# A change to a kernel

A Trainium2 kernel in Tile. Each change is traced through the code before it is run; then its result is given, and at the end why.

## The inputs

From the reference program:

~~~python
D_MODEL = 2048
BATCH = 1
SEQ = 256
DEPTH = 2
HEAD_DIM = 128
MIX_WIDTH = D_MODEL
GDN_HEADS = MIX_WIDTH // (2 * HEAD_DIM)
GDN_WIDTH = GDN_HEADS * HEAD_DIM
LRU_WIDTH = MIX_WIDTH - GDN_WIDTH
LRU_BLOCK = HEAD_DIM
LRU_BLOCKS = LRU_WIDTH // LRU_BLOCK
FOX_HEADS = MIX_WIDTH // (2 * HEAD_DIM)
FOX_WIDTH = FOX_HEADS * HEAD_DIM
MOBA_HEADS = (MIX_WIDTH - FOX_WIDTH) // HEAD_DIM
MOBA_WIDTH = MOBA_HEADS * HEAD_DIM
CONV_WIDTH = 4
GDN_CHUNK = 64
LRU_C = 8.0
FOX_Q_BLOCK = 128
MOBA_BLOCK = 256
MOBA_TOPK = 3
MOBA_Q_CHUNK = 16
ROPE_THETA = 500000.0
ROPE_DIM = HEAD_DIM // 4
D_FF = ((8 * D_MODEL + 3 * 256 - 1) // (3 * 256)) * 256
NORM_EPS = 1e-6
N_EVEN = (DEPTH + 1) // 2
N_ODD = DEPTH // 2
AB_SIZES = (GDN_WIDTH, GDN_WIDTH, GDN_WIDTH, GDN_WIDTH, GDN_HEADS, GDN_HEADS, LRU_WIDTH, LRU_WIDTH)
AB_IN = 4 * GDN_WIDTH + 2 * GDN_HEADS + 2 * LRU_WIDTH
CD_SIZES = (FOX_WIDTH, FOX_WIDTH, FOX_WIDTH, FOX_HEADS, MOBA_WIDTH, MOBA_WIDTH, MOBA_WIDTH)
~~~

The reference program's inputs, by name, type and shape:

~~~text
x: float32 [1, 256, 2048]
ab_norm: float32 [1, 2048]
ab_w_in: float32 [1, 2048, 6160]
ab_conv_qkv: float32 [1, 4, 3072]
ab_a_log: float32 [1, 8]
ab_dt_bias: float32 [1, 8]
ab_out_norm: float32 [1, 128]
ab_lru_conv_w: float32 [1, 4, 1024]
ab_lru_conv_b: float32 [1, 1024]
ab_lru_wa: float32 [1, 8, 128, 128]
ab_lru_ba: float32 [1, 1024]
ab_lru_wx: float32 [1, 8, 128, 128]
ab_lru_bx: float32 [1, 1024]
ab_lru_lambda: float32 [1, 1024]
ab_w_out: float32 [1, 2048, 2048]
cd_norm: float32 [1, 2048]
cd_w_in: float32 [1, 2048, 6152]
cd_f_bias: float32 [1, 8]
cd_w_out: float32 [1, 2048, 2048]
ffn_norm: float32 [2, 2048]
ffn_w_gate: float32 [2, 2048, 5632]
ffn_w_up: float32 [2, 2048, 5632]
ffn_w_down: float32 [2, 5632, 2048]
final_norm: float32 [2048]
~~~

## The kernel

This version passes the check below. Parts that the changes do not touch are left out, as marked.

~~~python
import concourse.bass as bass
from concourse import mybir
from concourse.mybir import dt
F32, F32R, I32 = dt.float32, dt.float32r, dt.int32
AF = mybir.ActivationFunctionType
ALU = mybir.AluOpType
AX = mybir.AxisListType
PSUM = bass.MemoryType.PSUM
D = 2048
T = 256
NK = D // 128
NH = 8
FF = 5632
NJ = FF // 128
NB = FF // 512
EPS = 1e-6
SCALE = 128 ** -0.5
_COLS = [("n0", 16), ("n1", 16), ("n2", 16), ("n3", 16), ("cq", 96), ("cl", 32), ("clb", 8),
         ("lba", 8), ("lbx", 8), ("lam", 8), ("on", 1), ("alog", 8), ("dtb", 8), ("fb", 8)]
COL, _o = {}, 0
for _n, _w in _COLS:
    COL[_n] = (_o, _o + _w)
    _o += _w
NCOL = _o
_TABS = [("ident", 128), ("e16", 16), ("e8", 8), ("ones", 128), ("vm", 128), ("u", 128), ("mz", 128), ("mneg", 128), ("mb", 128),
         ("ml", 32), ("i16", 16), ("half", 2)]
TAB, _o = {}, 0
for _n, _w in _TABS:
    TAB[_n] = (_o, _o + _w)
    _o += _w
NTAB = _o
NTAB0 = 152
HB = 8
class Phase:
    def tile(self, *a, **k):
        return self.pool.tile(*a, **k)
def body(tc, A, out):
    nc = tc.nc
    PE, S, V, G = nc.tensor, nc.scalar, nc.vector, nc.gpsimd
    from contextlib import ExitStack
    es = ExitStack()
    pool = lambda name, bufs, **kw: es.enter_context(tc.tile_pool(name=name, bufs=bufs, **kw))
    cst = pool("cst", 1)
    res = pool("res", 1)
    wr = pool("wr", 3)
    wh = pool("wh", 4)
    wl = pool("wl", 3)
    acc = pool("acc", 4, space=PSUM)
    msp = pool("msp", 4, space=PSUM)
    mx, ogp = Phase(), Phase()
    loads, more = [0], []
    def phase(mixer):
        st = ExitStack()
        sub = lambda name, bufs: st.enter_context(tc.tile_pool(name=name, bufs=bufs))
        ogp.pool = sub("og" if mixer else "hid", 3 if mixer else 1)
        mx.pool = sub("mx" if mixer else "fx", 1)
        more[:] = [] if mixer else [1]
        loads[0] = -12
        return st
    def ms(shape, name):
        return msp.tile(shape, F32, tag="ms", name=name)
    h = res.tile([128, 2, D], F32, name="h")
    X = res.tile([128, NK, 2, T], F32R, name="X", tag="X")
    tab = cst.tile([128, NTAB], F32, name="tab")
    col = cst.tile([128, NCOL], F32, name="col")
    nc.sync.dma_start(col[:, 0:16], A["col"][:, 0:16])
    wz = h[:, 0, 0:256]
    V.memset(wz, 0.0)
    S.activation(wz[:, 0:1], wz[:, 1:2], AF.Copy)
    Pz = ms([128, 256], "Pz")
    for _ in range(6):
        PE.matmul(Pz, wz[:, 128:256], wz[:, 0:256], start=True, stop=True)
    tb = {n: tab[:, a:b] for n, (a, b) in TAB.items()}
    cl = {n: col[:, a:b] for n, (a, b) in COL.items()}
    def rsqrt(y, x, tmp):
        V.tensor_scalar(out=tmp.bitcast(I32), in0=x.bitcast(I32), scalar1=1, scalar2=None, op0=ALU.logical_shift_right)
        V.tensor_scalar(out=y.bitcast(I32), in0=tmp.bitcast(I32), scalar1=-1, scalar2=0x5F3759DF,
                        op0=ALU.mult, op1=ALU.add)
        for _ in range(3):
            V.tensor_tensor(out=tmp, in0=y, in1=y, op=ALU.mult)
            V.scalar_tensor_tensor(out=tmp, in0=tmp, scalar=-0.5, in1=x, op0=ALU.mult, op1=ALU.mult)
            V.scalar_tensor_tensor(out=y, in0=tmp, scalar=1.5, in1=y, op0=ALU.add, op1=ALU.mult)
    def log1p_exp_negabs(y, x, n, name):
        u = mx.tile([128, n], F32, name=name + "_u", tag="sm", bufs=12)
        z = mx.tile([128, n], F32, name=name + "_z", tag="sm", bufs=12)
        z2 = mx.tile([128, n], F32, name=name + "_z2", tag="sm", bufs=12)
        V.scalar_tensor_tensor(out=u, in0=x, scalar=-1.0, in1=x, op0=ALU.mult, op1=ALU.min)
# ... lines 88 to 91 left out
        V.tensor_tensor(out=z, in0=z, in1=u, op=ALU.mult)
        V.tensor_tensor(out=z2, in0=z, in1=z, op=ALU.mult)
        V.tensor_scalar(out=y, in0=z2, scalar1=2.0 / 19, scalar2=2.0 / 17, op0=ALU.mult, op1=ALU.add)
# ... lines 95 to 97 left out
        V.tensor_tensor(out=y, in0=y, in1=z, op=ALU.mult)
    tasks, done = [], set()
    count = [0]
    def start(gen, pace=2):
        if next(gen, tasks) is not tasks:
            tasks.append([count[0], gen, pace])
    def step(t):
        tasks.remove(t)
        if next(t[1], tasks) is not tasks:
            tasks.append([count[0], *t[1:]])
    def run(gen):
        while True:
            try:
                next(gen)
            except StopIteration as e:
                return e.value
    def need(what):
        while what not in done:
            step(tasks[0])
    def finish():
        while tasks:
            step(tasks[0])
    def tick():
        count[0] += 1
        n = 0
        for t in list(tasks):
            if count[0] - t[0] >= t[2] and n < 2:
                step(t)
                n += 1
    def load(src):
        loads[0] += 1
        if more and loads[0] > 0 and loads[0] % 4 == 0:
            raw = mx.tile([128, 1024], F32, name="raw4", tag="raw4", bufs=1)
        else:
            raw = wr.tile([128, 1024], F32, name="raw")
        nc.sync.dma_start(raw, src)
        return raw
    def split(raw):
        hi = wh.tile([128, 1024], F32R, name="whi")
        lo = wl.tile([128, 1024], F32R, name="wlo")
        S.copy(hi, raw)
        V.tensor_sub(lo, raw, hi.bitcast(F32))
        return hi, lo
    def unit(src):
        return split(load(src))
    def wstat(src, wide=False, mid=None):
        n = 2 if wide else 1
        P = acc.tile([128, n, T], F32, name="Pw", tag="acc")
        for u in range(2):
            hi, lo = (t.rearrange("p (k n) -> p k n", n=128) for t in unit(src[u]))
            for kk in range(8):
                k = 8 * u + kk
                if wide:
                    PE.matmul(P.rearrange("p a b -> p (a b)"), hi[:, kk], X[:, k].rearrange("p a b -> p (a b)"),
                              start=k == 0, stop=False)
                else:
                    PE.matmul(P[:, 0], hi[:, kk], X[:, k, 0], start=k == 0, stop=False)
                    PE.matmul(P[:, 0], hi[:, kk], X[:, k, 1], start=False, stop=False)
                PE.matmul(P[:, 0], lo[:, kk], X[:, k, 0], start=False, stop=k == NK - 1)
            if u == 1 and mid:
                mid()
            tick()
        return P if wide else P[:, 0]
    def first(srcs, w):
        xt = ogp.tile([128, NK, T], F32, name="xt", tag="og")
        Ps = [ms([128, T], "Pw") for _ in srcs]
        for q in range(4):
            ks, c = slice(4 * q, 4 * q + 4), slice(q % 2 * 512, q % 2 * 512 + 512)
            nc.sync.dma_start(xt[:, ks], A["xt"][:, ks])
            if q % 2 == 0:
                ws = [(wr.tile([128, 1024], F32, name="raw"), wh.tile([128, 1024], F32R, name="whi"),
                       wl.tile([128, 1024], F32R, name="wlo")) for _ in srcs]
            for i, (raw, _, _) in enumerate(ws):
                nc.sync.dma_start(raw[:, c], srcs[i][q // 2][:, c])
            if q == 0:
                nc.sync.dma_start(tab[:, 0:NTAB0], A["tab"][:, 0:NTAB0])
                nc.sync.dma_start(col[:, 16:], A["col"][:, 16:])
            for k in range(4 * q, 4 * q + 4):
                S.activation(X[:, k, 0], xt[:, k], AF.Copy, scale=w[:, k:k + 1])
                V.scalar_tensor_tensor(out=X[:, k, 1], in0=xt[:, k], scalar=w[:, k:k + 1], in1=X[:, k, 0].bitcast(F32),
                                       op0=ALU.mult, op1=ALU.subtract)
            for P, (raw, hi, lo) in zip(Ps, ws):
                S.copy(hi[:, c], raw[:, c])
                V.tensor_sub(lo[:, c], raw[:, c], hi[:, c].bitcast(F32))
                hi, lo = (t.rearrange("p (k n) -> p k n", n=128) for t in (hi, lo))
                for k in range(4 * q, 4 * q + 4):
                    PE.matmul(P, hi[:, k % 8], X[:, k, 0], start=k == 0, stop=False)
                    PE.matmul(P, hi[:, k % 8], X[:, k, 1], start=False, stop=False)
                    PE.matmul(P, lo[:, k % 8], X[:, k, 0], start=False, stop=k == NK - 1)
        return Ps
    def scaled(P, name, scale=1.0, tag="t1", bufs=5):
        a = mx.tile([128, T], F32, name=name, tag=tag, bufs=bufs)
        S.copy(a, P[:, 1])
        V.tensor_tensor(out=a, in0=P[:, 0], in1=a, op=ALU.add)
        if scale == 1.0:
            V.tensor_tensor(out=a, in0=a, in1=nrm["rb"], op=ALU.mult)
        else:
            V.scalar_tensor_tensor(out=a, in0=a, scalar=scale, in1=nrm["rb"], op0=ALU.mult, op1=ALU.mult)
        return a
    def xstat(xk, srcs, tail=0):
        Ps = [acc.tile([128, 512], F32, name=f"Px{t}", tag="acc") for t in range(2)]
        n = len(srcs) * 2
        held = []
        for u, src in enumerate(srcs):
            w = [t.rearrange("p (k n) -> p k n", n=512) for t in unit(src)]
            held.append((u, w))
            if u < len(srcs) - tail:
                todo, held = [(u, w, (0, 1))], []
            elif u < len(srcs) - 1:
                continue
            else:
                todo = [(*x, (t,)) for t in range(2) for x in held]
            for u1, (hi, lo), tt in todo:
                for kk in range(2):
                    k = 2 * u1 + kk
                    x = xk(k)
                    for t in tt:
                        ts = slice(t * 128, (t + 1) * 128)
                        PE.matmul(Ps[t], x[:, 0, ts], hi[:, kk], start=k == 0, stop=False)
                        PE.matmul(Ps[t], x[:, 0, ts], lo[:, kk], start=False, stop=False)
                        PE.matmul(Ps[t], x[:, 1, ts], hi[:, kk], start=False, stop=k == n - 1)
            tick()
        return Ps
    ssp = res.tile([128, 2, 4], F32, name="ssp")
    nrm = {}
    def sumsq(g, *ts):
        for t in ts or range(2):
            j = mx.tile([128, 512], F32, name="junk", tag="t2", bufs=4)
            S.activation(j, h[:, t, g * 512:(g + 1) * 512], AF.Square, accum_out=ssp[:, t, g:g + 1])
    def to_x(g, w, late=False):
        if late:
            yield
        for kt in range(4 * g, 4 * g + 4):
            P = ms([128, T], "Pt")
            for t in range(2):
                PE.transpose(P[:, t * 128:(t + 1) * 128], h[:, t, kt * 128:(kt + 1) * 128], tb["ident"])
            S.activation(X[:, kt, 0], P, AF.Copy, scale=w[:, kt:kt + 1])
            V.scalar_tensor_tensor(out=X[:, kt, 1], in0=P, scalar=w[:, kt:kt + 1], in1=X[:, kt, 0].bitcast(F32),
                                   op0=ALU.mult, op1=ALU.subtract)
    def rstd():
        x = mx.tile([128, 2], F32, name="rx", tag="sm", bufs=12)
        tmp = mx.tile([128, 2], F32, name="rt", tag="sm", bufs=12)
        rs = res.tile([128, 2], F32, name="rs", tag="rs", bufs=2)
        V.tensor_reduce(out=x, in_=ssp, axis=AX.X, op=ALU.add)
        V.tensor_scalar(out=x, in0=x, scalar1=1.0 / D, scalar2=EPS, op0=ALU.mult, op1=ALU.add)
        rsqrt(rs, x, tmp)
        nrm["rs"] = rs
    def rstd_rows():
        rs = nrm["rs"]
        dg = mx.tile([128, 2, 128], F32, name="dg", tag="t1", bufs=5)
        P = ms([128, 2, 128], "Prb")
        for t in range(2):
            V.tensor_scalar_mul(dg[:, t], tb["ident"], rs[:, t:t + 1])
            PE.matmul(P[:, t], tb["ones"], dg[:, t], start=True, stop=True)
        rb = res.tile([128, T], F32, name="rb", tag="rb", bufs=1)
        S.copy(rb, P.rearrange("p a b -> p (a b)"))
        nrm["rb"] = rb
    def out_proj(xk, srcs4, then=None, tail=0):
        for g in range(4):
            Ps = xstat(xk, srcs4(g), tail if g == 3 else 0)
            for t in range(2):
                hs = h[:, t, g * 512:(g + 1) * 512]
                V.tensor_tensor(out=hs, in0=Ps[t], in1=hs, op=ALU.add)
            if then:
                then(g)
    def norm_then(w):
        def f(g):
            sumsq(g)
            start(to_x(g, w, late=True))
            if g == 3:
                finish()
        return f
    def total(a, b, name):
        t = mx.tile([128, 1024], F32, name=name, tag="T", bufs=3)
        V.tensor_tensor(out=t, in0=a, in1=b, op=ALU.add)
        hi = mx.tile([128, 1024], F32R, name="thi", tag="thi", bufs=2)
        lo = mx.tile([128, 1024], F32R, name="tlo", tag="tlo", bufs=2)
        S.copy(hi, t)
        V.tensor_sub(lo, t, hi.bitcast(F32))
        return t, (hi, lo)
    def combine(x4):
        f = mx.tile([128, 4, T], F32, name="cf", tag="cf", bufs=1)
        c = mx.tile([128, 4, 2, 128], F32, name="cc4", tag="cc4", bufs=1)
        r = mx.tile([128, 2, 4, 2, 128], F32R, name="comb", tag="comb", bufs=2)
        V.tensor_tensor(out=f, in0=x4[:, :, 0].bitcast(F32), in1=x4[:, :, 1].bitcast(F32), op=ALU.add)
        a11, a21, a12, a22 = (f[:, 2 * j:2 * j + 2, t * 128:(t + 1) * 128] for j in range(2) for t in range(2))
        for i, (x, y) in enumerate(((a21, a22), (a21, a11), (a22, c[:, 1]), (a12, c[:, 2]))):
            V.tensor_tensor(out=c[:, i], in0=x, in1=y, op=ALU.subtract)
        S.copy(r[:, 0], c)
        V.tensor_tensor(out=r[:, 1], in0=c, in1=r[:, 0].bitcast(F32), op=ALU.subtract)
        return r
    class Bank:
        def __init__(self, t, n):
            self.t, self.n, self.i = t, n, 0
        def add(self, A, B):
            hi, lo = (t.rearrange("p (k n) -> p k n", n=512) for t in B)
            for kk in range(2):
                xh, xl = A(kk)
                PE.matmul(self.t, xh, hi[:, kk], start=self.i == kk == 0, stop=False)
                PE.matmul(self.t, xh, lo[:, kk], start=False, stop=False)
                PE.matmul(self.t, xl, hi[:, kk], start=False, stop=kk == 1 and self.i == self.n - 1)
            self.i += 1
    def block(src, x, comb, nd, hooks, tail=0, lead=2):
        plain = [(i, u) for m in range(nd) if m not in comb for u in (2 * m, 2 * m + 1) for i in range(2)]
        n, ns = len(plain) // 2, len(comb)
        F = [[Bank(acc.tile([128, 512], F32, name=f"F{t}{i}", tag="acc"), n + (ns if t * i == 0 else 0)) for i in range(2)]
             for t in range(2)]
        M = [Bank(ms([128, 512], f"M{j}"), ns) for j in range(4)]
        def xs(k, t):
            return [x(k)[:, j, t * 128:(t + 1) * 128] for j in range(2)]
        def seven(m):
            c = comb[m]()
            cx = lambda i: lambda kk: [c[:, j, i, kk] for j in range(2)]
            q = lambda j, t: lambda kk: xs(4 * m + 2 * j + kk, t)
            b11 = load(src(0, 2 * m))
            M[0].add(q(0, 0), split(b11))
            yield
            b12 = load(src(1, 2 * m))
            t, w = total(b11, b12, "T1")
            M[1].add(cx(0), w)
            yield
            b22 = load(src(1, 2 * m + 1))
            F[0][1].add(cx(3), split(b22))
            yield
# ... lines 322 to 325 left out
            yield
            b21 = load(src(0, 2 * m + 1))
            F[0][0].add(q(1, 0), split(b21))
            yield
            F[1][0].add(q(1, 1), total(t, b21, "T4")[1])
            yield
        def ends():
            c1, v, w5, w7 = (mx.tile([128, 512], F32, name=f"e{i}", tag=f"e{i}", bufs=1) for i in range(4))
            S.copy(c1, M[0].t)
            for o, a, b, op in ((v, M[2], c1, ALU.subtract), (w5, M[1], v, ALU.add), (v, M[3], v, ALU.add), (w7, M[3], w5, ALU.add)):
                V.tensor_tensor(out=o, in0=a.t, in1=b, op=op)
            return [[c1, w5], [v, w7]]
        sevens = [s for m in comb for s in [seven(m)] for _ in range(7)]
        trail = 3 if nd > 3 else 2
        gaps = max(len(plain) - lead - trail, 1)
        held, e, k = [], None, 0
        for j, (i, u) in enumerate(plain):
            if j in hooks:
                hooks[j]()
            w = unit(src(i, u))
            held.append((i, u, w))
            if j < len(plain) - tail:
                todo, held = [(*held[0], (0, 1))], []
            elif j < len(plain) - 1:
                continue
            else:
                todo = [(*y, (t,)) for t in range(2) for y in held]
            for i1, u1, w1, tt in todo:
                for t in tt:
                    F[t][i1].add(lambda kk: xs(2 * u1 + kk, t), w1)
            tick()
            while k < len(sevens) and k < (j - lead + 2) * len(sevens) // gaps:
                next(sevens[k])
                k += 1
                if k == len(sevens):
                    e = ends()
        return [[y.t for y in f] for f in F], e
    def ffn(L, then, fin=None):
        gu, dn = A[f"gu{L}"], A[f"dn{L}"]
        todo, cx, ch = [], {}, {}
        def turn():
            hid, j, t, a = todo.pop(0)
            P = ms([128, 4, 128], "Ph")
            for i in range(4):
                PE.transpose(P[:, i], a[:, i * 128:(i + 1) * 128], tb["ident"])
            d = hid[:, 4 * j:4 * j + 4, :, t * 128:(t + 1) * 128]
            S.copy(d[:, :, 0], P)
            V.tensor_tensor(out=d[:, :, 1], in0=P, in1=d[:, :, 0].bitcast(F32), op=ALU.subtract)
        b = 0
        for piece in (4, 4, 3):
            hid = ogp.tile([128, 16, 2, T], F32R, name="hid", tag="hid")
            for j in range(piece):
                hooks = {2: turn, 3: turn} if todo else {}
                if b == 0:
                    hooks[4] = lambda: cx.update({0: combine(X[:, 0:4])})
                    hooks[8] = rstd
                if j == 1:
                    hooks[5] = lambda: ch.update({0: combine(hid[:, 0:4])})
                F, e = block(lambda i, u: gu[b, u, i], lambda k: X[:, k], {0: lambda: cx[0]}, 4, hooks, lead=2 if b else 5)
                a = [mx.tile([128, 512], F32, name=f"fa{t}", tag="fa", bufs=4) for t in range(2)]
                for t in range(2):
# ... lines 387 to 412 left out
    def small_proj(src, n):
        raw = mx.tile([128, NK, n], F32, name="sraw", tag="t1", bufs=5)
        nc.sync.dma_start(raw, src)
        w = mx.tile([128, NK, 2, n], F32R, name="sw2", tag="t2", bufs=4)
        S.copy(w[:, :, 0], raw)
        V.tensor_sub(w[:, :, 1], raw, w[:, :, 0].bitcast(F32))
        P = ms([2 * n, 2 * T], "Ps")
# ... lines 420 to 422 left out
        sp = mx.tile([2 * n, 2, T], F32, name="sp", tag="t2", bufs=4)
        S.copy(sp.rearrange("p a b -> p (a b)"), P)
        yield
        Q = ms([128, 2, n], "Psq")
# ... lines 427 to 430 left out
        o = mx.tile([128, 2, n], F32, name="so", tag="so", bufs=1)
# ... lines 432 to 434 left out
    def conv(P, w, bias=None):
        x = mx.tile([128, T], F32, name="cx", tag="cx", bufs=2)
        if len(P.shape) == 3:
            S.copy(x, P[:, 1])
            V.tensor_tensor(out=x, in0=P[:, 0], in1=x, op=ALU.add)
            P = x
        V.tensor_tensor(out=x, in0=P, in1=nrm["rb"], op=ALU.mult)
        c = mx.tile([128, T], F32, name="cv", tag="cv", bufs=4)
# ... lines 443 to 450 left out
    def mixer0():
        W = A["w0w"]
        beta = mx.tile([128, 2, NH], F32, name="beta")
        gg = mx.tile([128, 2, NH], F32, name="gg")
        eG = mx.tile([128, 2, 2, NH], F32, name="eG")
        neG = mx.tile([128, NH], F32, name="neG")
        def gates():
            yield
            ba = yield from small_proj(A["w0s"], 16)
            S.activation(beta, ba[:, :, 0:NH], AF.Sigmoid)
            ea = mx.tile([128, NH], F32, name="ea")
            S.activation(ea, cl["alog"], AF.Exp)
            xa = mx.tile([128, 2, NH], F32, name="xa", tag="sm", bufs=12)
            for t in range(2):
                V.tensor_tensor(out=xa[:, t], in0=ba[:, t, NH:], in1=cl["dtb"], op=ALU.add)
            xaf, ggf = (t.rearrange("p a b -> p (a b)") for t in (xa, gg))
            yield from log1p_exp_negabs(ggf, xaf, 16, "sp")
            V.scalar_tensor_tensor(out=ggf, in0=xaf, scalar=0.0, in1=ggf, op0=ALU.max, op1=ALU.add)
            for t in range(2):
                V.scalar_tensor_tensor(out=gg[:, t], in0=gg[:, t], scalar=-1.0, in1=ea, op0=ALU.mult, op1=ALU.mult)
            for _ in range(3):
                yield
            Pc = ms([128, 2, 16], "Pcum")
            PE.matmul(Pc[:, 0], tb["u"], ggf, start=True, stop=True)
            PE.matmul(Pc[:, 1], tb["vm"], ggf, start=True, stop=True)
            S.activation(eG.rearrange("p a b c -> p a (b c)"), Pc, AF.Exp)
            V.tensor_scalar_mul(neG, eG[:, 0, 1], -1.0)
            done.add("gates")
        c8 = mx.tile([128, 8], F32, name="c8")
        def lru_rate():
            nl = mx.tile([128, 16], F32, name="nl", tag="nl", bufs=1)[:, 0:8]
            V.tensor_scalar_mul(nl, cl["lam"], -1.0)
            yield from log1p_exp_negabs(c8, nl, 8, "sl")
            V.scalar_tensor_tensor(out=c8, in0=nl, scalar=0.0, in1=c8, op0=ALU.max, op1=ALU.add)
            V.tensor_scalar_mul(c8, c8, 8.0)
            done.add("rate")
        lsc = []
        HS = mx.tile([128, 8, T], F32, name="HS", tag="hs", bufs=1)
        def lru_tile(n, P, lw):
            R, XI = lsc[0][:, 0], lsc[0][:, 1]
            xc = conv(P, cl["cl"][:, 4 * n:4 * n + 4], cl["clb"][:, n:n + 1])
            yield
            Pg = ms([128, 2, T], "Pgate")
            PE.matmul(Pg[:, 0], lw[:, 0], xc, start=True, stop=True)
            PE.matmul(Pg[:, 1], lw[:, 1], xc, start=True, stop=True)
            S.activation(R[:, n], Pg[:, 0], AF.Sigmoid, bias=cl["lba"][:, n:n + 1])
            S.activation(XI[:, n], Pg[:, 1], AF.Sigmoid, bias=cl["lbx"][:, n:n + 1])
            S.activation(R[:, n], R[:, n], AF.Copy, scale=c8[:, n:n + 1])
            V.tensor_tensor(out=XI[:, n], in0=XI[:, n], in1=xc, op=ALU.mult)
            done.add(f"lru{n}")
        def lru_scan():
# ... lines 502 to 504 left out
            R, XI = lsc[0][:, 0], lsc[0][:, 1]
# ... lines 506 to 512 left out
            for n in range(0, 10, 2):
                if n < 8:
                    a2 = mx.tile([128, 2, T], F32, name="a2", tag="t2", bufs=4)
# ... lines 516 to 533 left out
        def head_conv(hd, i, P, dst):
            c = conv(P, cl["cq"][:, 4 * (8 * i + hd):4 * (8 * i + hd) + 4])
            if dst is None:
                S.activation(c, c, AF.Silu)
                return c
            for ch in range(2):
                S.activation(dst[ch], c[:, ch * 128:(ch + 1) * 128], AF.Silu)
        def pair_task(pr):
# ... lines 542 to 545 left out
            x, tmp, r = (mx.tile([128, 2, 2, 2], F32, name=f"ss{i}", tag="sm", bufs=12) for i in range(3))
            decs = []
            for j, hd in enumerate(hds):
                qk = qks[hd]
                sq = mx.tile([128, 2, 2, 128], F32, name="sq", tag="t2", bufs=4)
                vg = mx.tile([128, 2, 128], F32, name="vg", tag="t1", bufs=5)
# ... lines 552 to 562 left out
                dec = mx.tile([128, 2, 128], F32, name="dec", tag="t1", bufs=5)
# ... lines 564 to 568 left out
            if h0 == 0:
                cols[gr] = mx.tile([128, 4, 2, 4], F32, name="cc", tag="cc", bufs=2)
# ... lines 571 to 576 left out
            for hh, (hd, dec) in enumerate(zip(hds, decs), h0):
# ... lines 578 to 581 left out
                vt = mx.tile([128, 2, 128], F32, name="vt", tag="vt", bufs=HB)
                kt = mx.tile([128, 128], F32, name="kt", tag="kt", bufs=HB)
# ... lines 584 to 591 left out
                if hh == 0:
                    mats[gr] = ogp.tile([128, 4, 8, 128], F32, name="gsc", tag="og")
# ... lines 594 to 606 left out
        def group_task(gr):
# ... lines 608 to 612 left out
            Xi = mx.tile([128, 8, 32], F32, name="Xi", tag="xi", bufs=1)
            Vc = mx.tile([128, 8, 32], F32, name="Vc", tag="t1", bufs=5)
            L = mx.tile([128, 8, 16], F32, name="L16", tag="l16", bufs=3)
            Xs = mx.tile([128, 8, 16], F32, name="X16", tag="l16", bufs=3)
            tmp = mx.tile([128, 8, 16], F32, name="tmp16", tag="l16", bufs=3)
            def to_px():
                for q in range(4):
                    s = slice(32 * q, 32 * q + 32)
                    V.transpose(out=Px[s, :, s], in_=Xi[s])
# ... lines 622 to 628 left out
            for l in range(1, 15):
# ... lines 630 to 633 left out
                V.tensor_tensor(out=Xs[:, :, 0:n], in0=Xs[:, :, 0:n], in1=tmp[:, :, 0:n], op=ALU.subtract)
                if l % 2 == 0 and l < 14:
                    yield
            for i in range(2):
                V.tensor_scalar_mul(Xi[:, :, 16 * i:16 * i + 16], Xs, tb["half"][:, i:i + 1])
            to_px()
            yield
            yield
            quarters = [slice(32 * i, 32 * i + 32) for i in range(4)]
            P1 = ms([128, 8, 32], "Pi1")
            for m in range(8):
                for s in quarters:
                    PE.matmul(P1[s, m], Cb[s, m, s], Xi[s, m], start=True, stop=True)
            V1 = mx.tile([128, 8, 32], F32, name="V1", tag="t1", bufs=5)
# ... lines 648 to 657 left out
            V1 = mx.tile([128, 8, 32], F32, name="V3", tag="t1", bufs=5)
            pairs = [(slice(b0, b0 + 32), slice(b0 + 32, b0 + 64)) for b0 in (0, 64)]
            for a, b in pairs:
                for m in range(8):
# ... lines 662 to 669 left out
            for a, b in pairs:
                V.tensor_scalar_mul(Px[a, :, b], P2[a], -1.0)
            Sst, outs = None, []
            cc = cols[gr]
            for ch in range(2):
                z = [heads[hd][1][:, ch] for hd in hds]
                yield
                if ch == 1:
                    zt = mx.tile([128, 4, 128], F32, name="zv", tag="t2", bufs=4)
                    Pks = ms([128, 4, 128], "Pks")
                    for hh, hd in enumerate(hds):
                        PE.matmul(Pks[:, hh], heads[hd][0][:, 0], Sst[:, hh], start=True, stop=True)
                    for hh, hd in enumerate(hds):
                        V.scalar_tensor_tensor(out=zt[:, hh], in0=Pks[:, hh], scalar=neG[:, hd:hd + 1],
                                               in1=z[hh], op0=ALU.mult, op1=ALU.add)
# ... lines 685 to 689 left out
                y = mx.tile([128, 4, 128], F32, name="y", tag="t2", bufs=4)
# ... lines 691 to 693 left out
                c1 = mx.tile([128, 4, 128], F32, name="c1", tag="t2", bufs=4)
# ... lines 695 to 703 left out
                if ch == 0:
                    PS = ms([128, 4, 128], "PS")
                    for hh, hd in enumerate(hds):
                        PE.matmul(PS[:, hh], heads[hd][2], y[:, hh], start=True, stop=True)
                    Sst = mx.tile([128, 4, 128], F32, name="Sst", tag="Sst", bufs=1)
# ... lines 709 to 712 left out
                o = mx.tile([128, 4, 128], F32, name="orw", tag="orw", bufs=2)
                S.copy(o, Po)
                if ch == 1:
                    yield
                    Pq = ms([128, 4, 128], "Pq")
                    for hh, hd in enumerate(hds):
                        PE.matmul(Pq[:, hh], heads[hd][0][:, 1], Sst[:, hh], start=True, stop=True)
                    for hh, hd in enumerate(hds):
                        V.scalar_tensor_tensor(out=o[:, hh], in0=Pq[:, hh], scalar=eG[:, 0, 1, hd:hd + 1], in1=o[:, hh],
                                               op0=ALU.mult, op1=ALU.add)
                outs.append(o)
            while gr not in zs:
                yield
            so = mx.tile([128, 2, 4], F32, name="sso", tag="sm", bufs=12)
            for ch, o in enumerate(outs):
                for hh in range(4):
                    j = mx.tile([128, 128], F32, name="junk2", tag="t2", bufs=4)
                    S.activation(j, o[:, hh], AF.Square, accum_out=so[:, ch, hh:hh + 1])
            yield
            r2 = mx.tile([128, 2, 4], F32, name="rq4b", tag="sm", bufs=12)
            r3 = mx.tile([128, 2, 4], F32, name="rq4c", tag="sm", bufs=12)
            V.tensor_tensor(out=so, in0=so, in1=cc[:, 0], op=ALU.mult)
            V.tensor_tensor(out=so, in0=so, in1=cc[:, 0], op=ALU.mult)
            V.tensor_scalar(out=so, in0=so, scalar1=1.0 / 128, scalar2=EPS, op0=ALU.mult, op1=ALU.add)
            rsqrt(r2, so, r3)
            V.tensor_tensor(out=r2, in0=r2, in1=cc[:, 0], op=ALU.mult)
            yield
            for ch, o in enumerate(outs):
                for hh, hd in enumerate(hds):
                    V.scalar_tensor_tensor(out=o[:, hh], in0=o[:, hh], scalar=r2[:, ch, hh:hh + 1],
                                           in1=zs[gr][:, ch, hh * 128:(hh + 1) * 128], op0=ALU.mult, op1=ALU.mult)
            if gr == 0:
                mats["O"] = ogp.tile([128, 8, 2, T], F32R, name="Od", tag="og")
            yield
            for ch, o in enumerate(outs):
                PT = ms([128, 4, 128], "PT")
                for hh in range(4):
                    PE.transpose(PT[:, hh], o[:, hh], tb["ident"])
                d = mats["O"][:, 4 * gr:4 * gr + 4, :, ch * 128:(ch + 1) * 128]
                S.activation(d[:, :, 0], PT, AF.Copy, scale=cl["on"][:, 0:1])
                V.scalar_tensor_tensor(out=d[:, :, 1], in0=PT, scalar=cl["on"][:, 0:1], in1=d[:, :, 0].bitcast(F32),
                                       op0=ALU.mult, op1=ALU.subtract)
            done.add(f"group{gr}")
        def zproj(zg):
            Ps = xstat(lambda k: X[:, k], [A["w0x"][zg, u] for u in range(8)])
            if zg == 1:
                need("group0")
            zsil = mx.tile([128, 2, 512], F32, name="zsil", tag="zs", bufs=1)
            for t in range(2):
                S.activation(zsil[:, t], Ps[t], AF.Silu, scale=nrm["rs"][:, t:t + 1])
            zs[zg] = zsil
        waiting, qks, vals = [], {}, {}
        def convs(n):
            for hd, which, P in [waiting.pop(0) for _ in waiting[:n]]:
                if hd not in qks:
                    qks[hd] = [mx.tile([128, 2, 128], F32, name=f"qk{ch}", tag=f"qk{ch}", bufs=(4, HB)[ch]) for ch in range(2)]
                c = head_conv(hd, (1, 0, 2)[which], P, [q[:, which] for q in qks[hd]] if which < 2 else None)
                if which == 2:
                    vals[hd] = c
                elif which == hd % 2 == 1:
                    start(pair_task(hd // 2))
        def ready():
            rstd_rows()
            start(gates())
        order = [(2 * p + i, which) for p in range(4) for i, which in ((0, 0), (0, 1), (1, 0), (1, 1), (0, 2), (1, 2))]
        tile_of = lambda hd, which: W[16 + 3 * hd + which]
        waiting += [(*o, P) for o, P in zip(order, first([tile_of(*o) for o in order[:3]], cl["n0"]))]
        for n, o in enumerate(order[3:]):
            waiting.append((*o, wstat(tile_of(*o), True, mid=ready if n == 1 else None)))
            if n == 0:
                for g in range(4):
                    nc.sync.dma_start(h[:, :, g * 512:(g + 1) * 512], A["x"][:, :, g * 512:(g + 1) * 512])
                    sumsq(g)
                nc.sync.dma_start(tab[:, NTAB0:], A["tab"][:, NTAB0:])
                rstd()
                start(lru_rate())
                continue
            convs(2)
            if o == (NH - 1, 2):
                convs(8)
            if o[1] == 2 and o[0] % 4 == 3:
                start(group_task(o[0] // 4))
        lsc.append(ogp.tile([128, 2, 8, T], F32, name="lsc", tag="og"))
        for n in range(8):
            lw = mx.tile([128, 2, 128], F32, name="lw", tag="t1", bufs=5)
            nc.sync.dma_start(lw, A["lruw"][n])
            start(lru_tile(n, wstat(W[n], True), lw))
        start(lru_scan(), 1)
        zproj(0)
        zproj(1)
        Ol = ogp.tile([128, 8, 2, T], F32R, name="Ol", tag="og")
        for n in range(8):
            u = scaled(wstat(W[8 + n], True), "ly", tag="cv", bufs=4)
            S.activation(u, u, AF.Gelu_apprx_tanh)
            need(f"hs{n}")
# ... lines 808 to 810 left out
        wo = A["wo0"]
        out_proj(lambda k: Ol[:, k], lambda g: [wo[g, 4 + u] for u in range(4)])
        finish()
        Od = mats["O"]
        out_proj(lambda k: Od[:, k], lambda g: [wo[g, u] for u in range(4)], norm_then(cl["n1"]))
    def mixer1():
        W = A["w1w"]
        lf = mx.tile([128, 2, NH], F32, name="lf")
        nf = mx.tile([8, 2, T], F32R, name="nf", tag="Sst", bufs=1)
        def forget():
            ff = yield from small_proj(A["w1s"], 8)
            xf = mx.tile([128, 2, NH], F32, name="xf", tag="nl", bufs=1)
            for t in range(2):
                V.tensor_tensor(out=xf[:, t], in0=ff[:, t], in1=cl["fb"], op=ALU.add)
            xff, lff = (t.rearrange("p a b -> p (a b)") for t in (xf, lf))
            yield from log1p_exp_negabs(lff, xff, 16, "ls")
            V.scalar_tensor_tensor(out=lff, in0=xff, scalar=0.0, in1=lff, op0=ALU.min, op1=ALU.subtract)
            yield
            Pf = ms([8, 2, 128], "Pf")
            PE.matmul(Pf[:, 0], lf[:, 0], tb["u"], start=True, stop=True)
            PE.matmul(Pf[:, 1], lf[:, 0], tb["ones"], start=True, stop=False)
            PE.matmul(Pf[:, 1], lf[:, 1], tb["u"], start=False, stop=True)
            S.activation(nf[:, 0], Pf.rearrange("p a b -> p (a b)"), AF.Copy, scale=-1.0)
            V.scalar_tensor_tensor(out=nf[:, 1], in0=Pf.rearrange("p a b -> p (a b)"), scalar=-1.0,
                                   in1=nf[:, 0].bitcast(F32), op0=ALU.mult, op1=ALU.subtract)
            done.add("forget")
        rope = mx.tile([32, 2, T], F32, name="rope", tag="zs", bufs=1)
        nc.sync.dma_start(rope, A["rope"])
        vv = ogp.tile([128, 2, 2, 1024], F32, name="vv", tag="og")
        Of = ogp.tile([128, 8, 2, T], F32R, name="Of", tag="og")
        Om = ogp.tile([128, 8, 2, T], F32R, name="Om", tag="og")
        def values(i):
            for g in range(2):
                Ps = xstat(lambda k: X[:, k], [A["w1x"][2 * i + g, u] for u in range(8)])
                if i == g == 0:
                    rstd()
                    start(forget())
                for t in range(2):
                    V.tensor_scalar_mul(vv[:, i, t, g * 512:(g + 1) * 512], Ps[t], nrm["rs"][:, t:t + 1])
        def attend(i, hd, q, k, O):
            if i == 0:
                sel = mx.tile([8, 128], F32R, name="sel", tag="kt", bufs=HB)
                S.copy(sel, tb["ident"][0:8, hd:hd + 1].to_broadcast([8, 128]))
            yield
            sc = ms([128, 3, 128], "Psc")
            wide = sc[:, 1:3].rearrange("p a b -> p (a b)")
            for dst, qs, ks in ((sc[:, 0], slice(0, 128), slice(0, 128)), (wide, slice(128, 256), slice(0, 256))):
                PE.matmul(dst, q[:, qs], k[:, ks], start=True, stop=i == 1)
                if i == 0:
                    PE.matmul(dst, sel, nf[:, 0, ks], start=False, stop=False)
                    PE.matmul(dst, sel, nf[:, 1, ks], start=False, stop=True)
            p = mx.tile([128, 3, 128], F32, name="pr", tag="t2", bufs=4)
            m = mx.tile([128, 2], F32, name="mxx", tag="sm", bufs=12)
            s = mx.tile([128, 2], F32, name="sxx", tag="sm", bufs=12)
            blocks = (p[:, 0], p[:, 1:3].rearrange("p a b -> p (a b)"))
            V.tensor_tensor(out=p[:, 0], in0=sc[:, 0], in1=tb["mneg"], op=ALU.add)
            V.tensor_tensor(out=blocks[1], in0=wide, in1=tab[:, TAB["mz"][0]:TAB["mneg"][1]], op=ALU.add)
            for b in range(2):
                V.tensor_reduce(out=m[:, b:b + 1], in_=blocks[b], axis=AX.X, op=ALU.max)
            V.tensor_scalar_mul(m, m, -1.0)
            for b in range(2):
# ... lines 872 to 876 left out
            PT = ms([128, 3, 128], "PpT")
            for b in range(3):
                PE.transpose(PT[:, b], p[:, b], tb["ident"])
            pt = mx.tile([128, 3, 128], F32, name="pt", tag="t2", bufs=4)
            S.copy(pt, PT)
            yield
            Po = ms([128, T], "PoT")
            vs = slice(hd * 128, (hd + 1) * 128)
            PE.matmul(Po, vv[:, i, 0, vs], pt[:, 0:2].rearrange("p a b -> p (a b)"), start=True, stop=False)
            PE.matmul(Po[:, 128:256], vv[:, i, 1, vs], pt[:, 2], start=False, stop=True)
            S.copy(O[:, hd, 0], Po)
            V.tensor_tensor(out=O[:, hd, 1], in0=Po, in1=O[:, hd, 0].bitcast(F32), op=ALU.subtract)
        rot = [(r + 16) % 32 for r in range(32)]
        def qk_head(i, hd):
            r = []
            for which in range(2):
                t = scaled(wstat(W[16 * i + 2 * hd + which], True), "qkt", SCALE if which == 0 else 1.0, "vt", HB)
                if i == 1:
                    sw = mx.tile([32, T], F32, name="sw", tag="t1", bufs=5)
                    V.stream_shuffle(sw, t[0:32], rot)
                    V.tensor_tensor(out=sw, in0=sw, in1=rope[:, 1], op=ALU.mult)
                    V.tensor_tensor(out=t[0:32], in0=t[0:32], in1=rope[:, 0], op=ALU.mult)
                    V.tensor_tensor(out=t[0:32], in0=t[0:32], in1=sw, op=ALU.add)
                r.append(t)
            return r
        for i, O in ((0, Of), (1, Om)):
            values(i)
# ... lines 904 to 909 left out
        wo = A["wo1"]
        out_proj(lambda k: Of[:, k], lambda g: [wo[g, u] for u in range(4)])
        finish()
        out_proj(lambda k: Om[:, k], lambda g: [wo[g, 4 + u] for u in range(4)], norm_then(cl["n3"]))
    with phase(True):
        mixer0()
    with phase(False):
        ffn(0, norm_then(cl["n2"]))
    with phase(True):
        mixer1()
    cs = [slice(i * 512, (i + 1) * 512) for i in range(4)]
    fo = []
    def first_half(g):
        if g == 0:
            fo.append(res.tile([128, 3, D], F32, name="fin", tag="X"))
            nc.sync.dma_start(fo[0][:, 2], A["fw"].to_broadcast([128, D]))
        sumsq(g)
        for t in range(2):
            V.tensor_tensor(out=fo[0][:, t, cs[g]], in0=h[:, t, cs[g]], in1=fo[0][:, 2, cs[g]], op=ALU.mult)
        if g == 1:
            V.tensor_reduce(out=part, in_=ssp[:, :, 0:2], axis=AX.X, op=ALU.add)
            V.tensor_scalar(out=part, in0=part, scalar1=1.0 / D, scalar2=EPS, op0=ALU.mult, op1=ALU.add)
            S.activation(pre, part, AF.Sqrt)
    def second_half(t):
        o = fo[0][:, t]
        for g in (2, 3):
            sumsq(g, t)
            V.tensor_tensor(out=o[:, cs[g]], in0=h[:, t, cs[g]], in1=fo[0][:, 2, cs[g]], op=ALU.mult)
        x, y, z = (f[:, t:t + 1] for f in (xf, yf, zf))
        V.scalar_tensor_tensor(out=z, in0=ssp[:, t, 2:3], scalar=1.0 / D, in1=part[:, t:t + 1], op0=ALU.mult, op1=ALU.add)
        V.scalar_tensor_tensor(out=x, in0=ssp[:, t, 3:4], scalar=1.0 / D, in1=z, op0=ALU.mult, op1=ALU.add)
        S.activation(y, x, AF.Sqrt)
        V.reciprocal(y, y)
        V.tensor_tensor(out=z, in0=y, in1=y, op=ALU.mult)
        V.scalar_tensor_tensor(out=z, in0=z, scalar=-0.5, in1=x, op0=ALU.mult, op1=ALU.mult)
        V.scalar_tensor_tensor(out=y, in0=z, scalar=1.5, in1=y, op0=ALU.add, op1=ALU.mult)
# ... lines 946 to 951 left out
    part, pre, xf, yf, zf = (res.tile([128, 2], F32, name=f"fin{i}") for i in range(5))
# ... lines 953 to 955 left out
def layout(inputs):
    import numpy as np
    I = {k: np.asarray(v) for k, v in inputs.items()}
    f = np.float32
    ca = np.ascontiguousarray
    def wtiles(w, cols):
        return ca(np.stack([w[:, c:c + 128].reshape(-1, 128, 128).reshape(2, 8, 128, 128).transpose(0, 2, 1, 3).reshape(2, 128, -1)
                            for c in cols]))
    def xgroups(w, cols):
        return ca(np.stack([w[:, c:c + 512].reshape(-1, 2, 128, 512).transpose(0, 2, 1, 3).reshape(-1, 128, 1024)
                            for c in cols]))
# ... lines 967 to 1017 left out
def kernel(**inputs):
# ... lines 1019 to 1024 left out
    A = {n: nc.dram_tensor(f"in_{n}", a.shape, dt.from_np(a.dtype), kind="ExternalInput").ap() for n, a in arrays.items()}
    out = nc.dram_tensor("out_h", (128, 2, D), F32, kind="ExternalOutput").ap()
# ... lines 1027 to 1031 left out
~~~

## The check

Each version is built for the chip and then run in the instruction-level simulator with its race detector on. The run must end, and the outputs must be finite and agree with the reference within bounds. A version can fail by a data race, a semaphore race, a deadlock, NaN or inf, wrong values, a read of memory that it has not written, or a refusal by the build. The simulator fills memory that was never written with NaN and refuses most reads of bytes that still belong to an earlier tile. Tile gives a tile its slot at its first write; tiles of one tag take their slots in the order in which the code first writes them, while other ready work may be reordered; a deadlock over slots is found when the kernel is built.

## Change 1, to the kernel above

~~~diff
--- before.py
+++ after.py
@@ -68,7 +68,7 @@
     V.memset(wz, 0.0)
     S.activation(wz[:, 0:1], wz[:, 1:2], AF.Copy)
     Pz = ms([128, 256], "Pz")
-    for _ in range(6):
+    for _ in range(5):
         PE.matmul(Pz, wz[:, 128:256], wz[:, 0:256], start=True, stop=True)
     tb = {n: tab[:, a:b] for n, (a, b) in TAB.items()}
     cl = {n: col[:, a:b] for n, (a, b) in COL.items()}
@@ -140,9 +140,9 @@
         return hi, lo
     def unit(src):
         return split(load(src))
-    def wstat(src, wide=False, mid=None):
+    def wstat(src, wide=False, mid=None, spare=False):
         n = 2 if wide else 1
-        P = acc.tile([128, n, T], F32, name="Pw", tag="acc")
+        P = ms([128, n, T], "Pw") if spare else acc.tile([128, n, T], F32, name="Pw", tag="acc")
         for u in range(2):
             hi, lo = (t.rearrange("p (k n) -> p k n", n=128) for t in unit(src[u]))
             for kk in range(8):
@@ -160,31 +160,53 @@
         return P if wide else P[:, 0]
     def first(srcs, w):
         xt = ogp.tile([128, NK, T], F32, name="xt", tag="og")
-        Ps = [ms([128, T], "Pw") for _ in srcs]
-        for q in range(4):
-            ks, c = slice(4 * q, 4 * q + 4), slice(q % 2 * 512, q % 2 * 512 + 512)
+        rawb = ogp.tile([128, 4, 1024], F32, name="rawb", tag="og")
+        lob = ogp.tile([128, 4, 1024], F32R, name="lob", tag="og")
+        Ps = [acc.tile([128, T], F32, name="Pw", tag="acc") for _ in srcs]
+        for k0, k1 in ((0, 2), (2, 4), (4, 8), (8, 12), (12, 16)):
+            v, ks, c = k0 // 8, slice(k0, k1), slice(k0 % 8 * 128, k0 % 8 * 128 + (k1 - k0) * 128)
             nc.sync.dma_start(xt[:, ks], A["xt"][:, ks])
-            if q % 2 == 0:
-                ws = [(wr.tile([128, 1024], F32, name="raw"), wh.tile([128, 1024], F32R, name="whi"),
-                       wl.tile([128, 1024], F32R, name="wlo")) for _ in srcs]
-            for i, (raw, _, _) in enumerate(ws):
-                nc.sync.dma_start(raw[:, c], srcs[i][q // 2][:, c])
-            if q == 0:
+            if k0 == 0:
+                raws = [wr.tile([128, 1024], F32, name="raw") for _ in range(3)] + [h[:, 1, 0:1024]]
+            elif k0 == 8:
+                raws = [rawb[:, i] for i in range(4)]
+            if k0 % 8 == 0:
+                his = [wh.tile([128, 1024], F32R, name="whi") for _ in srcs]
+                los = [wl.tile([128, 1024], F32R, name="wlo") for _ in range(3)] + [lob[:, v]]
+            for raw, src in zip(raws, srcs):
+                nc.sync.dma_start(raw[:, c], src[v][:, c])
+            if k0 == 2:
                 nc.sync.dma_start(tab[:, 0:NTAB0], A["tab"][:, 0:NTAB0])
                 nc.sync.dma_start(col[:, 16:], A["col"][:, 16:])
-            for k in range(4 * q, 4 * q + 4):
+            for k in range(k0, k1):
                 S.activation(X[:, k, 0], xt[:, k], AF.Copy, scale=w[:, k:k + 1])
                 V.scalar_tensor_tensor(out=X[:, k, 1], in0=xt[:, k], scalar=w[:, k:k + 1], in1=X[:, k, 0].bitcast(F32),
                                        op0=ALU.mult, op1=ALU.subtract)
-            for P, (raw, hi, lo) in zip(Ps, ws):
+            for P, raw, hi, lo in zip(Ps, raws, his, los):
                 S.copy(hi[:, c], raw[:, c])
                 V.tensor_sub(lo[:, c], raw[:, c], hi[:, c].bitcast(F32))
                 hi, lo = (t.rearrange("p (k n) -> p k n", n=128) for t in (hi, lo))
-                for k in range(4 * q, 4 * q + 4):
+                for k in range(k0, k1):
                     PE.matmul(P, hi[:, k % 8], X[:, k, 0], start=k == 0, stop=False)
                     PE.matmul(P, hi[:, k % 8], X[:, k, 1], start=False, stop=False)
                     PE.matmul(P, lo[:, k % 8], X[:, k, 0], start=False, stop=k == NK - 1)
-        return Ps
+            if k0 % 4 == 0 and k1 > 2:
+                S.activation(xt[:, ks], xt[:, ks], AF.Square)
+            elif k0 == 2:
+                S.activation(xt[:, 0:4], xt[:, 0:4], AF.Square)
+        return Ps, xt
+    def squares(sq):
+        add = lambda a, b: V.tensor_tensor(out=sq[:, a], in0=sq[:, a], in1=sq[:, b], op=ALU.add)
+        add(slice(0, 4), slice(4, 8))
+        add(slice(8, 12), slice(12, 16))
+        yield
+        for a, n in ((8, 4), (2, 2), (1, 1)):
+            add(slice(0, n), slice(a, a + n))
+        yield
+        P = ms([128, 2], "Prs")
+        for t in range(2):
+            PE.matmul(P[:, t:t + 1], sq[:, 0, t * 128:(t + 1) * 128], tb["ones"][:, 0:1], start=True, stop=True)
+        rstd(P)
     def scaled(P, name, scale=1.0, tag="t1", bufs=5):
         a = mx.tile([128, T], F32, name=name, tag=tag, bufs=bufs)
         S.copy(a, P[:, 1])
@@ -234,12 +256,14 @@
             S.activation(X[:, kt, 0], P, AF.Copy, scale=w[:, kt:kt + 1])
             V.scalar_tensor_tensor(out=X[:, kt, 1], in0=P, scalar=w[:, kt:kt + 1], in1=X[:, kt, 0].bitcast(F32),
                                    op0=ALU.mult, op1=ALU.subtract)
-    def rstd():
+    def rstd(P=None):
         x = mx.tile([128, 2], F32, name="rx", tag="sm", bufs=12)
         tmp = mx.tile([128, 2], F32, name="rt", tag="sm", bufs=12)
         rs = res.tile([128, 2], F32, name="rs", tag="rs", bufs=2)
-        V.tensor_reduce(out=x, in_=ssp, axis=AX.X, op=ALU.add)
-        V.tensor_scalar(out=x, in0=x, scalar1=1.0 / D, scalar2=EPS, op0=ALU.mult, op1=ALU.add)
+        if P is None:
+            V.tensor_reduce(out=x, in_=ssp, axis=AX.X, op=ALU.add)
+            P = x
+        V.tensor_scalar(out=x, in0=P, scalar1=1.0 / D, scalar2=EPS, op0=ALU.mult, op1=ALU.add)
         rsqrt(rs, x, tmp)
         nrm["rs"] = rs
     def rstd_rows():
@@ -776,17 +800,17 @@
             start(gates())
         order = [(2 * p + i, which) for p in range(4) for i, which in ((0, 0), (0, 1), (1, 0), (1, 1), (0, 2), (1, 2))]
         tile_of = lambda hd, which: W[16 + 3 * hd + which]
-        waiting += [(*o, P) for o, P in zip(order, first([tile_of(*o) for o in order[:3]], cl["n0"]))]
-        for n, o in enumerate(order[3:]):
-            waiting.append((*o, wstat(tile_of(*o), True, mid=ready if n == 1 else None)))
+        Ps, sq = first([tile_of(*o) for o in order[:4]], cl["n0"])
+        waiting += [(*o, P) for o, P in zip(order, Ps)]
+        start(squares(sq), 1)
+        for n, o in enumerate(order[4:]):
+            waiting.append((*o, wstat(tile_of(*o), True, mid=ready if n == 1 else None, spare=n < 3)))
             if n == 0:
-                for g in range(4):
-                    nc.sync.dma_start(h[:, :, g * 512:(g + 1) * 512], A["x"][:, :, g * 512:(g + 1) * 512])
-                    sumsq(g)
                 nc.sync.dma_start(tab[:, NTAB0:], A["tab"][:, NTAB0:])
-                rstd()
                 start(lru_rate())
                 continue
+            if n >= 8 and n < 12:
+                nc.sync.dma_start(h[:, :, (n - 8) * 512:(n - 7) * 512], A["x"][:, :, (n - 8) * 512:(n - 7) * 512])
             convs(2)
             if o == (NH - 1, 2):
                 convs(8)
~~~

### Trace

1. The diff, in order.
   - Warm-up matmuls into `Pz` go from 6 to 5.
   - `wstat` gains `spare`, which takes `P` from `msp` (tag `ms`, 4 banks) instead of `acc`.
   - `first` takes tiles `rawb` and `lob` under tag `og` and four `acc` banks. It handles k pieces 0-2, 2-4, 4-8, 8-12 and 12-16, uses `h[:, 1, 0:1024]` as a fourth raw buffer, squares `xt` in place and returns it.
   - `squares` is new: it adds `sq` down to `sq[:, 0]`, runs two matmuls against `tb["ones"][:, 0:1]` into `Prs`, and calls `rstd(P)`.
   - `rstd` takes an optional PSUM input.
   - `mixer0` uses four first sources, starts `squares` with pace 1, marks n < 3 as spare, and moves the `h` loads to n = 8 to 11. The call to `rstd()` after the first `wstat` goes away.

2. Warm-up. The first pass of the loop has `start=True`, as has every other, and no later line shown reads `Pz`. One fewer changes no value.

3. PSUM banks. `acc` has 4 slots, and `first` takes four [128,256] fp32 tiles, each padded to its own bank. The four accumulation groups that are open together therefore do not share a zero region; the Trainium skill (PSUM) says a `first_mm` clears bits over the whole 2 KiB bank in the quadrants written. A spare tile is [128,2,256] fp32, exactly 2 KiB, one bank. At n = 0 one `ms` slot is spare and `Prs` takes another; at n = 1 a second spare is added, with `Prb` in `ready`. `convs(2)` at n = 1 begins consuming the waiting products. Nothing here fills four banks with tiles that wait on a fifth before n = 2.

4. Slots of `og`. `xt` is 16·256·4 = 16 KiB; `rawb` and `lob` are 4·1024·4 = 16 KiB each, the size already used under that tag with 3 slots. First writes come as `xt` (DMA at k0 = 0), `lob` (`V.tensor_sub` at k0 = 0 through `lob[:, v]`, v = 0), `rawb` (DMA at k0 = 8). Could `gsc` be stuck behind them? `rawb` is last read at k0 = 12 and `lob` by the last matmuls, while `xt` is last read by the matmuls in `squares`; all are emitted ahead of `pair_task`. It closes.

5. Indices in `first`. `c` is 0:256, 256:512, 512:1024, 0:512, 512:1024, so each half of a source (v = 0, then 1) is filled once. For k0 = 2, columns 256:512 hold k = 2, 3, which `hi[:, k % 8]` reads. At k0 = 8, four new `whi` tiles take the slots of the four old ones, whose last readers are the k0 = 4 matmuls. `start=k == 0` holds at k0 = 0 only and `stop` at k = 15 on the last `lo` product. `h[:, 1, 0:1024]` does not meet `wz = h[:, 0, 0:256]`, and the later load of `h` is ordered after its readers by Tile.

6. Squares in place. k0 = 0 has k1 = 2, so the first branch is skipped and so is the `elif`; at k0 = 2 the `elif` squares 0:4; at 4, 8, 12 `k0 % 4 == 0` squares each piece. Each comes after that piece's readers into `X`. All 16 rows are squared once. The folds 0:4 += 4:8, 8:12 += 12:16, then 0:4 += 8:12, 0:2 += 2:4, 0:1 += 1:2 leave the sum of all 16 in `sq[:, 0]`. The arithmetic is right.

7. Is `nrm["rs"]` set before `ready` calls `rstd_rows`? `count[0]` is 0, because `first` never calls `tick()`. `start(squares(sq), 1)` runs to the first `yield` and appends `[0, gen, 1]`. In the n = 0 `wstat`, u = 0 ends with `tick()`: count 1, 1 - 0 >= 1, so the three folds run and the task is stored with 1. u = 1 ends with `tick()`: count 2, 2 - 1 >= 1, so the matmuls and `rstd(P)` run. `ready` is called at n = 1, u = 1. So `rs` exists under that name in time, and this closes.

8. The same trace fixes when the new operand `tb["ones"][:, 0:1]` is read: in the second tick, inside the n = 0 call of `wstat`. Who has written those bytes by then? `_TABS` gives `ident` 0:128, `e16` 128:144, `e8` 144:152, `ones` 152:280. `NTAB0 = 152`. `first` issues `nc.sync.dma_start(tab[:, 0:NTAB0], A["tab"][:, 0:NTAB0])`, at k0 = 2, which ends at column 151. Column 152 is the first one not loaded.

9. The remaining load is `nc.sync.dma_start(tab[:, NTAB0:], A["tab"][:, NTAB0:])`, inside `if n == 0:`, after `waiting.append((*o, wstat(...)))` has returned. Both ticks lie inside that `wstat`, so the code writes the two `PE.matmul(P[:, t:t + 1], ..., tb["ones"][:, 0:1], ...)` before the DMA. Could the scheduler put the DMA ahead? Tile tracks dependencies in traced order: the matmul is the earlier read and the DMA the later write of the same column, so the edge makes the DMA wait for the read. No schedule repairs it; the order makes the stale read certain.

10. Did the earlier version read `ones` this early? Its first use there is `PE.matmul(P[:, t], tb["ones"], dg[:, t], ...)` in `rstd_rows`, called through `mid` at n = 1, after the n = 0 branch has issued the load. Only `squares` is ahead of it. Could an omitted line load the column sooner? The lines between the creation of `tab` and the loop in `mixer0` that are left out lie in `log1p_exp_negabs` and task bodies; none of the tasks that could hold them is started before `squares`, and `layout` and `kernel` only handle DRAM arrays. Nothing printed writes column 152 earlier.

11. Consequence. Each row of `Prs` is a product over 128 partitions with a column of bytes never written, which the simulator holds as NaN. `rstd` would then pass it into `rs`, and so into `rb` and the projections of the layer. The failure is met first at the matmul's read.

12. The remaining operands. `V.tensor_scalar(out=x, in0=P, ...)` reads one PSUM input on the Vector engine, which the Trainium skill (PSUM) allows: at most one tensor input from PSUM. `P` is [128,2] like `x`. The `h` loads at n = 8 to 11 fall within `order[4:]`, which has 20 entries, and `h` is needed only in the `out_proj` additions afterwards. The dropped `sumsq` in `mixer0` has no other reader before the norm of `n1`, which fills `ssp` itself.

13. Weighing. Banks, slots, indices, folds and the task timing hold. One fault is found and it is certain on every schedule: the `ones` column is read in the n = 0 `wstat` while its load is issued after that call. The forecast is a read of never-written memory, with NaN as its visible trail.

Verdict before the run: it reads memory that it has not written, or goes out of bounds (chance of passing: 4 in 100).

### Result

The version read memory that it had not written, or went out of bounds.

~~~text
RuntimeError: Attempt to read data for sbuf tensor tab_78 (id: 8) accessed memory that's uninitialized
~~~

## Trying a fix

Steps 8 and 9 found this fault: `tab_78` is `tab`, and the uninitialized bytes are column 152, the first of `ones`, just past the `0:NTAB0` load. The load of `tab[:, NTAB0:]` must be issued before `squares` starts, so it moves there whole.

~~~diff
--- before.py
+++ after.py
@@ -803,9 +803,9 @@
         Ps, sq = first([tile_of(*o) for o in order[:4]], cl["n0"])
         waiting += [(*o, P) for o, P in zip(order, Ps)]
+        nc.sync.dma_start(tab[:, NTAB0:], A["tab"][:, NTAB0:])
         start(squares(sq), 1)
         for n, o in enumerate(order[4:]):
             waiting.append((*o, wstat(tile_of(*o), True, mid=ready if n == 1 else None, spare=n < 3)))
             if n == 0:
-                nc.sync.dma_start(tab[:, NTAB0:], A["tab"][:, NTAB0:])
                 start(lru_rate())
                 continue
~~~

Every matmul of `squares` is now traced after the write of column 152, so Tile makes it wait for that DMA. The two loads cover disjoint columns and add no tile. What remains is a doubt over banks: three spare products leave one `ms` bank for the tasks around n = 2, and left-out lines of `pair_task` may want more than one bank open at once. The unchanged consumption order makes that unlikely. Chance of passing: 86 in 100.

The patched version passed the check.

The run confirms the cause in the simulator; the patched version was not run on a chip. The patch cures the fault. "must be issued before `squares` starts" is too strong: with the split left at 152, the load has to be issued before the matmuls of the second tick, so a place between `start(squares(sq), 1)` and the loop would also do. Given up is the place behind the n = 0 product: the load of `tab[:, NTAB0:]` is now issued ahead of that product's weight loads.

## Why change 1 failed

The rule comes from the code and the message: a read traced before the first write of its bytes finds them unwritten, and Tile's tracking orders the later load after it.

The `rstd_rows` use of `tb["ones"]` was safe in the earlier kernel because `ready` ran at n = 1, after the load.

The result on a chip could be wrong too: the code makes it multiply by whatever SBUF holds, which can give a wrong `rs` (not run).

The trace in hindsight. The forecast before the run was right, by the true cause; steps 8 and 9 decided it. Recounted, column 152, count 1 and 2 for the ticks and 20 entries in `order[4:]` all hold.

Step 10 is false in saying that the omitted lines "lie in `log1p_exp_negabs` and task bodies": some also lie in `conv`, `block` and `ffn`, none of them called before this read.

Step 12 is false in saying that `h` "is needed only in the `out_proj` additions afterwards": `sumsq` and `PE.transpose` in `to_x` read it too.

Neither touches the finding. The pass of the patched version, which differs only in where the second part of `tab` is loaded, settles in the check the doubts over banks, slots and in-place squares. Nothing decisive rested on a left-out line.

To carry over. When a change moves the first use of a table column earlier, and the table is loaded in two parts, compare the column's offset with the split constant and find which load is written before the task step that reads it.
